# A change to a kernel

A Trainium2 kernel in raw Bass. Each change is traced through the code before it is run; then its result is given, and at the end why.

## The inputs

From the reference program:

~~~python
D_MODEL = 1024
BATCH = 1
SEQ = 256
DEPTH = 1
N_META = 16
CONV_DIM = 512
CONV_WIDTH = 31
N_HEADS = 8
QK_NOPE_DIM = 64
QK_ROPE_DIM = 32
QK_HEAD_DIM = QK_NOPE_DIM + QK_ROPE_DIM
V_HEAD_DIM = 64
Q_LORA_RANK = 256
KV_LORA_RANK = 128
ROPE_THETA = 10000.0
Q_BLOCK = 128
N_BRANCHES = 2
N_EXPERTS = 32
TOP_K = 4
D_FF = 1024
SWIGLU_LIMIT = 7.0
SWIGLU_ALPHA = 1.702
MOE_BLOCK = 256
NORM_EPS = 1e-6
NEG_INF = -1e30
COLS_CONV = 2 * CONV_DIM
COLS_Q = Q_LORA_RANK
COLS_KV = KV_LORA_RANK + QK_ROPE_DIM
COLS_GATE = N_BRANCHES * D_MODEL
IN_COLS = COLS_CONV + COLS_Q + COLS_KV + COLS_GATE
SPLITS = (COLS_CONV, COLS_CONV + COLS_Q, COLS_CONV + COLS_Q + COLS_KV)
kernel_name = 'hybrid_meta_conv_mla_moe_layer'
_drawn_inputs = setup_inputs
def setup_inputs(seed: int = 0) -> dict:
    key = jax.random.key(seed)
    ks = jax.random.split(key, 32)
    f32 = jnp.float32
    def w(k, shape, fan_in):
        return jax.random.normal(k, shape, f32) * (fan_in ** -0.5)
    def gain(k, shape):
        return 1.0 + 0.02 * jax.random.normal(k, shape, f32)
    def bias(k, shape, s=0.02):
        return s * jax.random.normal(k, shape, f32)
    Dp = DEPTH
    return {
        'x': jax.random.normal(ks[0], (BATCH, SEQ, D_MODEL), f32),
        'meta_tokens': jax.random.normal(ks[1], (N_META, D_MODEL), f32),
        'attn_norm_w': gain(ks[2], (Dp, D_MODEL)),
        'w_in': w(ks[3], (Dp, D_MODEL, IN_COLS), D_MODEL),
        'conv_dw_w': w(ks[4], (Dp, CONV_WIDTH, CONV_DIM), CONV_WIDTH),
        'conv_dw_b': bias(ks[5], (Dp, CONV_DIM)),
        'conv_ln_w': gain(ks[6], (Dp, CONV_DIM)),
        'conv_ln_b': bias(ks[7], (Dp, CONV_DIM)),
        'conv_pw2_w': w(ks[8], (Dp, CONV_DIM, D_MODEL), CONV_DIM),
        'q_a_norm_w': gain(ks[9], (Dp, Q_LORA_RANK)),
        'w_q_b': w(ks[10], (Dp, Q_LORA_RANK, N_HEADS * QK_HEAD_DIM), Q_LORA_RANK),
        'kv_a_norm_w': gain(ks[11], (Dp, KV_LORA_RANK)),
        'w_kv_b': w(ks[12], (Dp, KV_LORA_RANK, N_HEADS * (QK_NOPE_DIM + V_HEAD_DIM)), KV_LORA_RANK),
        'q_norm_w': gain(ks[13], (Dp, QK_HEAD_DIM)),
        'k_norm_w': gain(ks[14], (Dp, QK_HEAD_DIM)),
        'w_o_mla': w(ks[15], (Dp, N_HEADS * V_HEAD_DIM, D_MODEL), N_HEADS * V_HEAD_DIM),
        'gate_b': bias(ks[16], (Dp, COLS_GATE)),
        'w_out': w(ks[17], (Dp, D_MODEL, D_MODEL), D_MODEL),
        'ffn_norm_w': gain(ks[18], (Dp, D_MODEL)),
        'router_w': w(ks[19], (Dp, D_MODEL, N_EXPERTS), D_MODEL),
        'router_b': bias(ks[20], (Dp, N_EXPERTS), 0.01),
        'w_gate_up': w(ks[21], (Dp, N_EXPERTS, D_MODEL, 2 * D_FF), D_MODEL),
        'b_gate_up': bias(ks[22], (Dp, N_EXPERTS, 2 * D_FF)),
        'w_down': w(ks[23], (Dp, N_EXPERTS, D_FF, D_MODEL), D_FF),
        'b_down': bias(ks[24], (Dp, N_EXPERTS, D_MODEL)),
    }
def setup_inputs(seed=0):
    import zlib
    import numpy as np
    out = dict(_drawn_inputs(seed))
    spreads = {}
    factors = {'kv_a_norm_w': 3.008,
     'q_norm_w': 4.393,
     'k_norm_w': 3.296,
     'gate_b': 3.162,
     'b_gate_up': 5.309,
     'b_down': 6.093}
    for name, (base, spread) in spreads.items():
        noise = np.random.default_rng([zlib.crc32(name.encode()), seed]).standard_normal(out[name].shape)
        drawn = base * np.exp(spread * noise) if base else spread * noise
        out[name] = __import__('jax').numpy.asarray(drawn.astype(out[name].dtype))
    for name, factor in factors.items():
        out[name] = (out[name] * factor).astype(out[name].dtype)
    return out
~~~

## The kernel

This version passes the check below. Parts that the changes do not touch are left out, as marked.

~~~python
from contextlib import ExitStack
import numpy as np
import concourse.bass as bass
from concourse import mybir
F32 = mybir.dt.float32
BF16 = mybir.dt.bfloat16
I32 = mybir.dt.int32
U32 = mybir.dt.uint32
ALU = mybir.AluOpType
ACT = mybir.ActivationFunctionType
AX_X = mybir.AxisListType.X
P = 128
D = 1024
KD = D // P
SEQ = 256
# ... lines 16 to 18 left out
CT = CONV // P
TAPS = 31
PAD = TAPS - 1 - META
H = 8
NOPE, ROPE, VD = 64, 32, 64
# ... lines 24 to 29 left out
E = 32
TOPK = 4
FF = 1024
SLOTS = 64
EXTRA = SEQ * TOPK // SLOTS
GC, GR = 4, 2
DC, DR = 2, 4
PER, RING10 = GC + DC, 10
ROUND = 5
SIDE = [0, 1, 0, 1, 2]
# ... lines 40 to 43 left out
C_ID, C_ONE, C_TRI, C_MASK, C_IOTA, C_RK, C_RQ, C_SEL, C_END = 0, 128, 256, 384, 656, 913, 1009, 1073, 1105
R_ATTN, R_DWB, R_LNW, R_LNB, R_QA, R_KVA, R_GB, R_FFN, R_END = 0, 8, 12, 16, 20, 22, 23, 39, 47
def constants():
# ... lines 47 to 53 left out
    half = ROPE // 2
    inv = np.float32(10000.0) ** (-np.arange(half, dtype=np.float32) / np.float32(half))
    for col, first in [(C_RK, 0), (C_RK + 32, 128), (C_RK + 64, 256), (C_RQ, META), (C_RQ + 32, META + 128)]:
# ... lines 57 to 64 left out
def bank_plan():
    plan, turns = {}, [[] for _ in range(8)]
    def add(job, bank, release, value):
        plan[job] = (bank, len(turns[bank]), (release, value))
        turns[bank].append(job)
# ... lines 70 to 102 left out
        add(("ht",) + job, 7, "hT_ready" if i < 4 else "hT_last", i + 1 if i < 4 else 1)
    add(("lg", 0), 5, "logits_ready", 1)
    add(("rank", 0), 5, "rank_ready", 1)
# ... lines 106 to 124 stand in the diff
    with ctx:
        named = {}
        def sem(name):
            named[name] = ctx.enter_context(nc.semaphore(name))
            return named[name]
        GU, DN, W = 16384, 8192, 12248
        arena = ctx.enter_context(nc.sbuf_tensor("arena", [P, 2 * GU + DN + W], F32))
        psum = ctx.enter_context(nc.psum_tensor("psum", [P, 8, 512], F32))
        def words(at, n):
            return arena[:, at:at + n]
# ... lines 135 to 137 left out
        CHUNK = 4096
        slot_at = [A0 + CHUNK, A0 + 2 * CHUNK, A0, A0 + 3 * CHUNK, D0, D0 + CHUNK] + [B0 + CHUNK * c for c in range(4)]
        slot_gu = [grid(at, GR, 2 * FF) for at in slot_at]
        slot_dn = [grid(at, DR, D) for at in slot_at]
        RING = 6
        win = [grid(A0 + 2048 * s, KD, 256) for s in range(RING)]
        at = A0 + 2048 * RING
# ... lines 145 to 162 left out
        at = B0 + 8192
# ... lines 164 to 171 left out
        at = W0 + C_END
# ... lines 173 to 175 left out
        WB = at
# ... lines 177 to 181 left out
        tmp = words(at, 2304)
        prob = grid(at, 2, L); at += 2 * L
        sm = grid(at, 2, L); at += 2 * L
        probT = words(at, 4 * 5 * P).rearrange("p (b h k) -> p b h k", b=2, h=2); at += 4 * 5 * P
        assert at <= W0 + W
        idle = words(WB, SEQ)
        hT = grid(WB, KD, P)
# ... lines 189 to 195 stand in the diff
        ph_first = grid(at, 2, SLOTS); at += 2 * SLOTS
        tk = words(at, 512); at += 512
        def half_words(at):
# ... lines 199 to 212 stand in the diff
        g_s = words(at, 512); at += 512
        aT = grid(at, 4, P); at += 512
        a_s = words(at, 512); at += 512
# ... lines 216 to 221 stand in the diff
        def cols(i, n):
            return small[:, i:i + n]
        ssx, rsx, knc, qnc, knr, qnr, hs = cols(0, 3), cols(3, 3), cols(6, 1), cols(7, 1), cols(8, 32), cols(40, 32), \
# ... lines 225 to 232 left out
        rankp, gate, maskt = (cols(i, 64).rearrange("p (t e) -> p t e", t=2) for i in (128, 192, 256))
        ovf = cols(320, 16)
        ove, ovb = cols(336, 16).bitcast(I32), cols(352, 16).bitcast(I32)
        bank_full = [sem(f"bank_full{b}") for b in range(8)]
        dve_step, act_step, pool_step = sem("dve_step"), sem("act_step"), sem("pool_step")
        in_ident, in_const, in_attn, in_rows, in_cols = (sem(n) for n in ("in_ident", "in_const", "in_attn", "in_rows", "in_cols"))
        in_x = [sem(f"in_x{t}") for t in range(3)]
        in_win = [sem(f"in_win{s}") for s in range(RING)]
# ... lines 241 to 246 stand in the diff
                     "kraw_ready qraw_ready ksq_ready qsq_ready khvar_ready khroot_ready qhvar_ready qhroot_ready k_ready q_ready "
                     "kT_ready qT_ready max_ready exp_ready prob_ready probT_ready gT_ready gates_ready oT_ready conv_step "
# ... lines 249 to 255 stand in the diff
        S = type("Semaphores", (), named)
        block = ctx.enter_context(nc.Block())
        TR = [P, P, META]
        pieces = ["kv", "q"] + [("c", j) for j in range(CT)] + [("g", j) for j in range(8)]
        win_parts = {"kv": [(0, COL_KV, KVL + ROPE)], "q": [(0, COL_Q, QL)]}
        win_parts.update({("c", j): [(0, P * j, P), (P, CONV + P * j, P)] for j in range(CT)})
        win_parts.update({("g", j): [(0, COL_G + 256 * j, 256)] for j in range(8)})
        piece_at = {name: (i % RING, 16 * sum(len(win_parts[pieces[k]]) for k in range(i % RING, i + 1, RING)))
# ... lines 264 to 274 left out
        def _(sp):
            sp.dma_start(xpos[0:META, 2, :], x[2 * P - META:SEQ, :]).then_inc(in_x[2], 16)
            sp.dma_start(xpos[0:META, 0, :], a["meta_tokens"]).then_inc(in_x[0], 16)
            sp.dma_start(xpos[META:P, 0, :], x[0:P - META, :]).then_inc(in_x[0], 16)
            sp.dma_start(xpos[:, 1, :], x[P - META:2 * P - META, :]).then_inc(in_x[1], 16)
            def load_win(i):
                slot, name = i % RING, pieces[i]
                if i >= RING:
                    sp.wait_ge(*piece_used[pieces[i - RING]])
                src = w_in.rearrange("(k p) c -> p k c", p=P)
                for to, frm, n in win_parts[name]:
                    sp.dma_start(win[slot][:, :, to:to + n], src[:, :, frm:frm + n]).then_inc(in_win[slot], 16)
            for i in range(2):
                load_win(i)
            sp.dma_start(const[:, P:C_END], a["const"][:, P:C_END]).then_inc(in_const, 16)
            for i in range(2, 4):
                load_win(i)
            sp.dma_start(wkvb, a["w_kv_b"][0]).then_inc(in_wkvb, 16)
            sp.dma_start(wqb, a["w_q_b"][0].rearrange("(k p) c -> p k c", p=P)).then_inc(in_wqb, 16)
            for i in range(4, 10):
                load_win(i)
            sp.dma_start(wo, a["w_o_mla"][0].rearrange("(k p) c -> p k c", p=P)).then_inc(in_wo, 16)
            sp.dma_start(pw2, a["conv_pw2_w"][0].rearrange("(k p) c -> p k c", p=P)).then_inc(in_pw2, 16)
            for i in range(10, len(pieces)):
                load_win(i)
            def load(e, piece, slot):
                w = weights_gu if piece < GC else weights_dn
                src = w[e:e + 1] if isinstance(e, int) else w[bass.ds(e, 1)]
                if piece < GC:
                    src = src[:, piece * GR * P:(piece + 1) * GR * P, :]
                    if isinstance(e, int) and e == 0:
                        src = src.rearrange("a (j p) f -> p (a j) f", j=GR)
                    else:
                        src = src.rearrange("a (p j) f -> p (a j) f", j=GR)
                else:
                    h = piece - GC
                    src = src[:, h * DR * P:(h + 1) * DR * P, :].rearrange("a (p j) f -> p (a j) f", j=DR)
                to = slot_gu[slot] if piece < GC else slot_dn[slot]
                sp.dma_start(to, src).then_inc(in_slot[slot], 16)
            def load_last():
                src = weights_dn[E - 1, DR * P:2 * DR * P, :].rearrange("(p j) f -> p j f", j=DR)
                slot = (E * PER - 1) % RING10
                for j in range(DR):
                    sp.dma_start(slot_dn[slot][:, j, :], src[:, j, :]).then_inc(in_last[j], 16)
            def load_piece(k):
                load(*piece_number(k), k % RING10)
            sp.wait_ge(*piece_used["g", 3])
            load_piece(0)
            sp.wait_ge(*piece_used["g", 5])
            load_piece(1)
            sp.wait_ge(S.oT_ready, 4)
# ... lines 326 to 328 left out
            for t in range(2):
                sp.dma_start(h1[:, t, :], x[t * P:(t + 1) * P, :]).then_inc(in_res, 16)
            sp.dma_start(rwt, a["router_w"][0].rearrange("(k p) e -> p k e", p=P)).then_inc(in_router, 16)
            sp.dma_start(router_bias, a["router_b"][0].partition_broadcast(P)).then_inc(in_router, 16)
            for k in (2, 3):
                load_piece(k)
            sp.wait_ge(S.ymix_ready, 4)
            load_piece(4)
            sp.wait_ge(S.mix_ready, 4)
            for k in (5, 6, 7):
                load_piece(k)
# ... lines 340 to 354 stand in the diff
                with sp.Fori(0, count) as j:
# ... lines 356 to 364 stand in the diff
        @block.gpsimd
        def _(pool):
# ... lines 367 to 382 left out
            nc.gpsimd.memset(probT[:, :, :, 0:2 * P], 0.0).then_inc(S.zero_clear, 1)
            pool.wait_ge(S.oT_ready, 4)
# ... lines 385 to 395 stand in the diff
            def fill(job):
                bank, turn, _ = plan[job]
                if turn:
                    release, value = plan[turns[bank][turn - 1]][2]
                    pe.wait_ge(named[release], value)
                return psum[:, bank, :]
            def filled(job, ins):
                ins.then_inc(bank_full[plan[job][0]], 1)
# ... lines 404 to 424 left out
            def project(b, piece, c0, m, n0, n):
                slot, value = piece_at[piece]
                pe.wait_ge(in_win[slot], value)
# ... lines 428 to 504 left out
            def gate_tile(s, first, last):
                b = fill(("gate", s)) if first == 0 else psum[:, plan["gate", s][0], :]
                slot, value = piece_at["g", s // 2]
# ... lines 508 to 565 left out
            def total(t, c):
                return psum[:, 2 * t + c, :]
# ... lines 568 to 576 left out
            def turn_state(part):
                t, c, n = part
                pe.wait_ge(S.h1_ready, OUT_PARTS.index(part) + 1)
# ... lines 580 to 586 left out
            def router(t, first, last):
                if first == 0:
                    pe.wait_ge(S.router_ready, 1)
                    fill(("lg", t))
                for k in range(first, last):
                    ins = mm(small_bank[:, LG[t]:LG[t] + E], hT[:, k, :], rwt[:, k, :], start=(t == 0 and k == 0),
# ... lines 593 to 600 stand in the diff
            turn_state(OUT_PARTS[0])
            project_out(OUT_PARTS[2], 2, 5)
            turn_state(OUT_PARTS[1])
            project_out(OUT_PARTS[2], 5, KD)
            pe.wait_ge(S.hT_ready, 2)
            router(0, 0, KD)
# ... lines 607 to 613 left out
            filled(("rank", 0), mm(small_bank[:, RANK + E:RANK + 2 * E], ones, maskt[:, 0, :], start=False, stop=False,
                                   skip_group_check=True))
# ... lines 616 to 619 left out
            project_out(OUT_PARTS[4], 4, KD)
            pe.wait_ge(S.hT_ready, 4)
            router(1, 4, 6)
            def gather_first(t):
                pe.wait_ge(S.place_ready, t + 1)
                for k in range(KD):
                    last = mm(psum[:, 6, k * SLOTS:(k + 1) * SLOTS], h1[:, t, k * P:(k + 1) * P],
# ... lines 627 to 632 stand in the diff
            pe.wait_ge(S.mask_ready, 2)
# ... lines 634 to 650 stand in the diff
                pe.wait_ge(S.split_ready, 2 * GC)
                pe.wait_ge(S.sT_ready, n)
                for k in range(KD):
                    for t in range(2):
                        for part in range(3):
                            last = mm(X[:, k * SLOTS:(k + 1) * SLOTS], xn3[:, t, part, k * P:(k + 1) * P],
                                      ph[i][:, t, :], start=(t == 0 and part == 0), stop=(t == 1 and part == 2))
                last.then_inc(S.gathered, 1)
            def turn(n, i):
                pe.wait_ge(S.xe_ready, n + 1)
                pe.wait_ge(S.built, n + 1)
# ... lines 662 to 706 stand in the diff
                        pe.wait_ge(in_slot[slot], loads)
                    for j in range(DR):
                        if h and in_pieces:
# ... lines 710 to 716 stand in the diff
                pe.wait_ge(S.y_ready, n + 1)
                for t in range(2):
                    for c in range(2):
                        last = mm(total(t, c), sT[i][64 * c:64 * c + 64, t, :], y_s[64 * c:64 * c + 64, :],
                                  start=False, stop=False, skip_group_check=True)
                    last.then_inc(S.scattered if t else S.scattered0, 1)
            def landed(k, more=0):
                return k % RING10, 16 * (k // RING10 + 1) + more
            def gu_of(n, more=0):
                return [landed(gate_up_piece(n, c), more) for c in range(GC)]
            def dn_of(n, more=0):
# ... lines 728 to 762 stand in the diff
            with pe.If(count > 0):
                with pe.Fori(0, count) as j:
# ... lines 765 to 774 stand in the diff
            f = nc.scalar.activation
            def full(job):
                bank, turn, _ = plan[job]
                act.wait_ge(bank_full[bank], turn + 1)
                return psum[:, bank, :]
# ... lines 780 to 785 left out
            act.dma_start(ident, a["const"][:, C_ID:C_ID + P]).then_inc(in_ident, 16)
# ... lines 787 to 795 left out
            for i, t in enumerate((2, 0, 1)):
# ... lines 797 to 800 left out
                f(rsx[:, t:t + 1], ssx[:, t:t + 1], ACT.Sqrt, scale=1.0 / D, bias=eps).then_inc(S.xroot_ready, 1)
# ... lines 802 to 811 left out
            nc.scalar.copy(kpeT, full("kpe")[:, 0:L]).then_inc(S.kpe_ready, 1)
            b = full("par")
            nc.scalar.copy(par[:, R_DWB:R_END], b[:, R_DWB:R_END])
            nc.scalar.copy(dw, b[:, 128:128 + TAPS * CT]).then_inc(S.par_ready, 1)
# ... lines 816 to 818 left out
            def conv_gate(j):
                if j >= 2:
                    act.wait_ge(S.convin_ready, j - 1)
                f(sig[:, j % 2, :], full(("cg", j))[:, 0:L], ACT.Sigmoid).then_inc(S.csig_ready, 1)
# ... lines 823 to 829 left out
            for t in range(3):
                for c in range(2):
# ... lines 832 to 835 left out
                    nc.scalar.copy(v_heads, b[:, :, NOPE:NOPE + VD]).then_inc(S.v_ready, 1)
# ... lines 837 to 900 left out
            def square_sum(part):
                t, c, n = OUT_PARTS[part]
                act.wait_ge(S.h1_ready, part + 1)
                f(squares[:, 0:n], h1[:, t, c:c + n], ACT.Square, accum_out=ssq[:, part:part + 1]).then_inc(S.ssq_ready, 1)
            def turned_in(part):
                t, c, n = OUT_PARTS[part]
                b = full(("ht",) + OUT_PARTS[part])[:, 0:n]
                nc.scalar.copy(hT[:, c // P:(c + n) // P, :], b.rearrange("p (k n) -> p k n", n=P)).then_inc(S.hT_ready, 1)
            def root(t, part):
                act.wait_ge(S.ssq_ready, part + 1)
# ... lines 911 to 927 left out
            for t in range(2):
                act.wait_ge(S.bound_ready, t + 1)
                y = tk[:, E * t:E * (t + 1)]
                f(y, y, ACT.Exp, bias=tk[:, 124 + t:125 + t]).then_inc(S.exp_done, 1)
            def high_part(m):
                t, c = m // GC, m % GC
                f(xn3[:, t, 0, 256 * c:256 * (c + 1)].rearrange("p (j q) -> p j q", j=GR),
                  h1[:, t, 256 * c:256 * (c + 1)].rearrange("p (q j) -> p j q", j=GR), ACT.Copy, scale=rsh[:, t:t + 1]
                  ).then_inc(S.hi_ready, 1)
            def middle_part(m):
                t, c = m // GC, m % GC
                act.wait_ge(S.remains_ready, m + 1)
                nc.scalar.copy(xn3[:, t, 1, 256 * c:256 * (c + 1)], remains[:, m % 2, :]).then_inc(S.mid_ready, 1)
# ... lines 941 to 947 left out
            X, Y = psum[:, 6, :], psum[:, 7, :]
            def turned_out(n, i):
                act.wait_ge(S.turned, n + 1)
                nc.scalar.copy(sT[i], X[:, 0:2 * P].rearrange("p (t s) -> p t s", t=2)).then_inc(S.sT_ready, 1)
            def sigmoid(n):
                act.wait_ge(S.g_ready, n + 1)
                f(sg, g_s, ACT.Sigmoid, scale=ALPHA).then_inc(S.sg_ready, 1)
            def act_out(n):
                act.wait_ge(S.aT_done, n + 1)
                nc.scalar.copy(aT, Y.rearrange("p (c s) -> p c s", c=4)).then_inc(S.aT_ready, 1)
            def result_out(n, last_act=None):
# ... lines 959 to 980 stand in the diff
            act.wait_ge(S.overflow_ready, 1)
            count = act.value_load(ovni[0:1, :], min_val=0, max_val=EXTRA)
            with act.If(count > 0):
                with act.Fori(0, count) as j:
                    n = j + E
                    turned_out(n, 0)
                    sigmoid(n)
# ... lines 988 to 996 stand in the diff
            tt, ts, stt = nc.vector.tensor_tensor, nc.vector.tensor_scalar, nc.vector.scalar_tensor_tensor
            def link(ins):
# ... lines 999 to 1001 left out
            def full(job):
                bank, turn, _ = plan[job]
                dve.wait_ge(bank_full[bank], turn + 1)
                return psum[:, bank, :]
            def scaled(i, t):
# ... lines 1007 to 1009 left out
                for c in range(parts):
                    part = xpos[0:r, t, c * D // parts:(c + 1) * D // parts]
                    ts(part, part, rsx[0:r, t:t + 1], None, ALU.mult).then_inc(S.xs_ready, 1)
            def turned_in(job):
# ... lines 1014 to 1017 left out
                tt(hnT[:, 4 * c:4 * c + n, t * P:t * P + r], b, w, ALU.mult).then_inc(S.hn_ready, 1)
            scaled(0, 2)
            nc.vector.tensor_copy(par[:, R_ATTN:R_ATTN + KD], full("pa")[:, 0:KD]).then_inc(S.pa_ready, 1)
# ... lines 1021 to 1027 left out
            def conv_in(j):
                b = full(("ca", j))
                dve.wait_ge(S.csig_ready, j + 1)
                tt(hc[:, j, PAD:], b[:, 0:L], sig[:, j % 2, :], ALU.mult).then_inc(S.convin_ready, 1)
# ... lines 1032 to 1048 left out
            ts(rsb, full("ssk")[:, 0:L], 1.0 / KVL, EPS, ALU.mult, ALU.add).then_inc(S.lvar_ready, 1)
            ts(rsb2, full("ssq")[:, 0:SEQ], 1.0 / QL, EPS, ALU.mult, ALU.add).then_inc(S.lvar_ready, 1)
# ... lines 1051 to 1063 left out
            def rotary(y, tiles, nr, rope, sq_ready):
                n, half = tiles * H, ROPE // 2
# ... lines 1066 to 1074 left out
                part = [tmp[:, (2 + i) * n * half:(3 + i) * n * half].rearrange("p (t h d) -> p t h d", t=tiles, h=H)
# ... lines 1076 to 1107 left out
            for s in range(2 * H):
                h, t = s // 2, s % 2
                b = full(("s", s))
                first = C_MASK + (P if t == 0 else 0)
# ... lines 1112 to 1141 left out
            tt(acc, acc, rsb2.unsqueeze(1).to_broadcast([P, CT, SEQ]), ALU.mult).then_inc(S.lny_ready, 1)
            attention_mix(2)
            attention_mix(3)
            dve.wait_ge(S.ymix_ready, 4)
# ... lines 1146 to 1162 left out
            def out_part(i):
                t, c, n = OUT_PARTS[i]
                y = h1[:, t, c:c + n]
                tt(y, full(("ho",) + OUT_PARTS[i])[:, 0:n], y, ALU.add).then_inc(S.h1_ready, 1)
            def rest_of(to, part, add):
                dve.wait_ge(S.ssq_ready, part + 1)
# ... lines 1169 to 1189 left out
            def gates(t):
# ... lines 1191 to 1194 left out
                ts(gate[:, t, :], gate[:, t, :], inv4[:, t:t + 1], None, ALU.mult).then_inc(S.gate_ready, 1)
            def columns(base):
                return iota[:, 1:1 + SLOTS] if isinstance(base, int) else iota[:, bass.ds(base, SLOTS)]
            def build_rows(e, i, t, base):
                col = slice(e, e + 1) if isinstance(e, int) else bass.ds(e, 1)
                return ts(ph[i][:, t, :], columns(base), rankp[:, t, col], None, ALU.is_equal)
# ... lines 1201 to 1239 stand in the diff
            out_part(1)
            out_part(2)
            link(rest_of(1, 2, EPS))
# ... lines 1243 to 1245 left out
            first = SIDE[-1]
# ... lines 1247 to 1250 left out
            nc.vector.tensor_copy(hT[:, 6:8, :], full(("ht",) + OUT_PARTS[4])[:, 0:2 * P].rearrange("p (k n) -> p k n", k=2)
                                  ).then_inc(S.hT_last, 1)
            scores_of(1)
            bounds(1)
# ... lines 1255 to 1269 stand in the diff
                if m >= 2:
                    dve.wait_ge(S.split_ready, m - 1)
                stt(remains[:, m % 2, :].rearrange("p (j q) -> p j q", j=GR),
                    h1[:, t, 256 * c:256 * (c + 1)].rearrange("p (q j) -> p j q", j=GR), rsh[:, t:t + 1],
                    xn3[:, t, 0, 256 * c:256 * (c + 1)].rearrange("p (j q) -> p j q", j=GR), ALU.mult, ALU.subtract
                    ).then_inc(S.remains_ready, 1)
            def low_part(m):
                t, c = m // GC, m % GC
                dve.wait_ge(S.mid_ready, m + 1)
                tt(xn3[:, t, 2, 256 * c:256 * (c + 1)], remains[:, m % 2, :], xn3[:, t, 1, 256 * c:256 * (c + 1)],
                   ALU.subtract).then_inc(S.split_ready, 1)
# ... lines 1281 to 1288 left out
            dve.wait_ge(S.cnt_ready, 1)
# ... lines 1290 to 1300 left out
            link(tt(turns1, turns1, turns2, ALU.add))
            link(ts(turns2, turns1, float(SLOTS), float(SLOTS + 1), ALU.mult, ALU.add))
            link(stt(ovf, turns1, -32.0, ovf, ALU.mult, ALU.add))
            nc.vector.tensor_copy(ove, ovf)
            nc.vector.tensor_copy(ovb, turns2)
            nc.vector.tensor_copy(ovni, ovn).then_inc(S.overflow_ready, 1)
# ... lines 1307 to 1329 stand in the diff
def kernel(**inputs):
    import concourse.bacc as bacc
    from concourse.bass_utils import run_bass_kernel_spmd
# ... lines 1333 to 1341 left out
~~~

## The check

Each version is built for the chip and then run in the instruction-level simulator with its race detector on. The run must end, and the outputs must be finite and agree with the reference within bounds. A version can fail by a data race, a semaphore race, a deadlock, NaN or inf, wrong values, a read of memory that it has not written, or a refusal by the build. The simulator fills memory that was never written with NaN and refuses most reads of bytes that still belong to an earlier tile.

## Change 1, to the kernel above

~~~diff
--- before.py
+++ after.py
@@ -106,19 +106,21 @@
     add(("lg", 1), 5, "logits_ready", 2)
     add(("rank", 1), 5, "rank_ready", 2)
     add("cnt", 7, "cnt_ready", 1)
-    add("gt", 7, "gateT_ready", 1)
     return plan, turns
 def gate_up_piece(n, c):
+    if n == E - 1:
+        return PER * n + c
     return PER * n - 2 + c if n else c
 def down_piece(n, h):
-    return PER * n + 8 + h if n < E - 1 else PER * E - 2 + h
+    if n >= E - 2:
+        return PER * n + 4 + h
+    return PER * n + 8 + h
+ORDER = {gate_up_piece(n, c): (n, c) for n in range(E) for c in range(GC)}
+ORDER.update({down_piece(n, h): (n, GC + h) for n in range(E) for h in range(DC)})
 def piece_number(k):
-    if k < GC:
-        return 0, k
-    if k >= PER * E - 2:
-        return E - 1, GC + k - (PER * E - 2)
-    n, off = (k + 2) // PER, (k + 2) % PER
-    return (n, off) if off < GC else (n - 1, off)
+    return ORDER[k]
+def piece_use(n, h):
+    return down_piece(n, h) + 1
 def layer(nc, a, out):
     plan, turns = bank_plan()
     ctx = ExitStack()
@@ -189,7 +191,7 @@
         mixT = grid(WB + 1024, KD, SEQ)
         h1 = grid(WB + 3072, 2, D)
         at = WB + 5248
-        bdown = words(at, D); at += D
+        at += D
         biasgu = words(at, FF); at += FF
         ov_s = words(at, 320)
         rwt = grid(at, KD, E); at += KD * E
@@ -199,14 +201,14 @@
             return words(at, 64).bitcast(BF16).rearrange("p (t s) -> p t s", t=2)
         wp = [grid(at, 2, P), grid(WB + 5248, 2, P), grid(at + 256, 2, P)]; at += 512
         ph = [half_words(at), half_words(WB + 5120), half_words(at + 64)]; at += 128
-        pick = [words(at, 64), words(WB + 5184, 64), words(at + 64, 64)]; at += 128
+        pick = [words(at, 64), words(WB + 5184, 64), rwt[:, 0:2, :].rearrange("p k e -> p (k e)"),
+                rwt[:, 2:4, :].rearrange("p k e -> p (k e)"), words(at + 64, 64)]; at += 128
         xe = [grid(at, KD, SLOTS), grid(WB + 5504, KD, SLOTS), grid(at + 512, KD, SLOTS)]; at += 1024
         sT = [grid(at, 2, P), grid(WB + 6016, 2, P), grid(at + 256, 2, P)]; at += 512
         fnw = words(at, KD); at += KD
         assert at <= W0 + W
         squares = xe[0].rearrange("p k s -> p (k s)")
         router_bias = tk[:, 384:384 + E]
-        gateT = tk[:, 128:384]
         xn3 = words(WB, 3072).bitcast(BF16).rearrange("p (t s d) -> p t s d", t=2, s=3)
         remains = xe[0].rearrange("p k s -> p (k s)").rearrange("p (b n) -> p b n", b=2)
         at = WB + 3072
@@ -216,6 +218,7 @@
         y_s = words(at, 512); at += 512
         sg = y_s
         ysb = grid(slot_at[2], 4, 512)
+        x_end = words(slot_at[3], D)
         ident, ones = const[:, C_ID:C_ID + P], const[:, C_ONE:C_ONE + P]
         tri, iota = const[:, C_TRI:C_TRI + P], const[:, C_IOTA:C_IOTA + 257]
         sel = const[:, C_SEL:C_SEL + E]
@@ -241,6 +244,7 @@
         in_wqb, in_wkvb, in_wo, in_pw2 = sem("in_wqb"), sem("in_wkvb"), sem("in_wo"), sem("in_pw2")
         in_wout, in_res, in_router, in_bias = sem("in_wout"), sem("in_res"), sem("in_router"), sem("in_bias")
         in_slot = [sem(f"in_slot{i}") for i in range(RING10)]
+        in_end = sem("in_end")
         in_last = [sem(f"in_last{j}") for j in range(DR)]
         for name in ("cols_clear pads_clear zero_clear pa_ready par_ready hn_act xss_ready xroot_ready xs_ready hn_ready "
                      "squares kpe_ready lvar_ready lroot_ready lat_ready csig_ready convin_ready v_ready "
@@ -249,7 +253,7 @@
                      "lnsum_ready lncent_ready lnsq_ready lnvar_ready lnroot_ready lny_ready silu_ready ymix_ready mix_ready "
                      "h1_ready ssq_ready rest_ready h1root_ready hT_ready hT_last "
                      "router_ready logits_ready bound_ready exp_done mask_ready rank_ready place_ready "
-                     "hi_ready remains_ready mid_ready split_ready cnt_ready gate_ready gateT_ready overflow_ready used built gathered "
+                     "hi_ready remains_ready mid_ready split_ready cnt_ready gate_ready overflow_ready used built gathered "
                      "xe_half xe_ready turned sT_ready g_ready a_step sg_ready act_ready aT_done aT_ready y_ready scattered0 scattered "
                      "fin_act fin_dve stored").split():
             sem(name)
@@ -340,15 +344,20 @@
             for k in (8, 9):
                 sp.wait_ge(S.h1_ready, 3 if k == 8 else 5)
                 load_piece(k)
-            with sp.Fori(0, (E - 2) // ROUND) as it:
+            rounds = (E - 2) // ROUND - 1
+            with sp.Fori(0, rounds) as it:
                 for k in range(RING10, RING10 + ROUND * PER):
                     e, piece = piece_number(k)
                     sp.wait_ge(S.used, ROUND * PER * it + (k - RING10 + 1))
                     load(ROUND * it + e, piece, k % RING10)
-            sp.wait_ge(S.used, PER * E - 2 - RING10 + 1)
-            load_piece(PER * E - 2)
-            sp.wait_ge(S.used, PER * E - 1 - RING10 + 1)
-            load_last()
+            for k in range(RING10 + ROUND * PER * rounds, PER * E):
+                sp.wait_ge(S.used, k - RING10 + 1)
+                if k < PER * E - 1:
+                    load_piece(k)
+                else:
+                    load_last()
+            sp.wait_ge(S.used, piece_use(E - 3, DC - 1))
+            sp.dma_start(x_end, x[0:P, :]).then_inc(in_end, 16)
             sp.wait_ge(S.overflow_ready, 1)
             count = sp.value_load(ovni[0:1, :], min_val=0, max_val=EXTRA)
             with sp.If(count > 0):
@@ -356,9 +365,9 @@
                     e = sp.value_load(ove[0:1, bass.ds(j, 1)], min_val=0, max_val=E - 1)
                     sp.wait_ge(S.used, PER * j + PER * E)
                     for piece in range(PER):
-                        load(e, piece, piece)
+                        load(e, piece, GC + piece)
             for i in range(4):
-                sp.wait_ge(S.fin_act if i < 2 else S.fin_dve, i % 2 + 1)
+                sp.wait_ge(*((S.fin_act, 1) if i == 2 else (S.fin_dve, min(i + 1, 3))))
                 sp.dma_start(out[0, (i // 2) * P:(i // 2 + 1) * P, (i % 2) * 512:(i % 2 + 1) * 512], ysb[:, i, :]
                              ).then_inc(S.stored, 16)
             sp.wait_ge(S.stored, 64)
@@ -385,11 +394,11 @@
             for o in range(2):
                 pool.dma_start(biasgu[E * o:E * (o + 1), :], a["b_gate_up"][0][:, FF * o:FF * (o + 1)]
                                ).then_inc(in_bias, 16)
+                pool.dma_start(biasgu[E * (2 + o):E * (3 + o), 0:512], a["b_down"][0][:, 512 * o:512 * (o + 1)]
+                               ).then_inc(in_bias, 16)
             with nc.allow_non_contiguous_dma(reason="the norm's weight in the order of the experts' rows"):
                 pool.dma_start(fnw.rearrange("p (c j) -> p c j", j=GR),
                                a["ffn_norm_w"][0].rearrange("(c p j) -> p c j", c=GC, j=GR)).then_inc(in_bias, 16)
-            pool.wait_ge(S.ymix_ready, 4)
-            pool.dma_start(bdown[0:E, :], a["b_down"][0]).then_inc(in_bias, 16)
         @block.tensor
         def _(pe):
             mm = nc.tensor.matmul
@@ -593,8 +602,9 @@
                              stop=(k == KD - 1), skip_group_check=True)
                 if last == KD:
                     filled(("lg", t), ins)
-            def residual(t, c):
-                mm(total(t, c), ident, h1[:, t, c * 512:(c + 1) * 512], start=True, stop=False, skip_group_check=True)
+            def residual(t, c, first, last):
+                mm(total(t, c)[:, first:last], ident, h1[:, t, c * 512 + first:c * 512 + last], start=(first == 0), stop=False,
+                   skip_group_check=True)
             project_out(OUT_PARTS[0], 0, KD)
             project_out(OUT_PARTS[1], 0, KD)
             project_out(OUT_PARTS[2], 0, 2)
@@ -627,6 +637,7 @@
                               ph_first[:, t, :], start=(t == 0 and k == 0), stop=(t == 1), skip_group_check=True)
                 return last
             turn_state(OUT_PARTS[4])
+            residual(1, 0, 0, 256)
             pe.wait_ge(S.hT_last, 1)
             router(1, 6, KD)
             gather_first(0)
@@ -634,17 +645,15 @@
             fill(("rank", 1))
             filled(("rank", 1), mm(small_bank[:, RANK + E:RANK + 2 * E], tri, maskt[:, 1, :], start=False, stop=True,
                                    skip_group_check=True))
+            b = fill("cnt")[:, 0:E]
+            mm(b, ones, maskt[:, 0, :], start=True, stop=False)
+            filled("cnt", mm(b, ones, maskt[:, 1, :], start=False, stop=True))
+            residual(1, 0, 256, 512)
             gather_first(1).then_inc(S.gathered, 1)
+            residual(1, 1, 0, 512)
             def free(bank):
                 release, value = plan[turns[bank][-1]][2]
                 pe.wait_ge(named[release], value)
-            def down_biases():
-                pe.wait_ge(S.gateT_ready, 1)
-                pe.wait_ge(in_bias, 64)
-                for t in range(2):
-                    for c in range(2):
-                        mm(total(t, c), gateT[0:E, t * P:(t + 1) * P], bdown[0:E, c * 512:(c + 1) * 512],
-                           start=False, stop=False, skip_group_check=True)
             G, U, X, Y = (psum[:, bank, :] for bank in range(4, 8))
             def gather(n, i):
                 pe.wait_ge(S.built, n + 1)
@@ -662,45 +671,42 @@
                 for t in range(2):
                     last = nc.tensor.transpose(X[:, t * P:(t + 1) * P], wp[i][:, t, :], ident)
                 last.then_inc(S.turned, 1)
-            def biases(i, first):
+            def biases(n, p, first):
+                if first:
+                    pe.wait_ge(S.built, n + 1)
+                    pe.wait_ge(S.g_ready, n)
+                    pe.wait_ge(S.a_step, 2 * n - 1)
                 for half in range(2):
                     for o, b in ((0, G), (1, U)):
-                        last = mm(b[64 * half:64 * half + 64, :], pick[i][E * o:E * (o + 1), :],
+                        last = mm(b[64 * half:64 * half + 64, :], pick[p][E * o:E * (o + 1), :],
                                   biasgu[E * o:E * (o + 1), half * 512:half * 512 + 512], start=first, stop=not first)
                 return last
-            def gate_up(n, i, pieces, bias_last=False):
-                if not bias_last:
-                    biases(i, True)
-                    pe.wait_ge(S.xe_ready, n + 1)
+            def gate_up_part(i, c, piece, first=False, last_stops=True):
+                slot, loads = piece
+                pe.wait_ge(in_slot[slot], loads)
+                for j in range(GR):
+                    k = GR * c + j
+                    for o, b in ((0, G), (FF, U)):
+                        for half in range(2):
+                            last = mm(b[64 * half:64 * half + 64, :], xe[i][:, k, :],
+                                      slot_gu[slot][:, j, o + half * 512:o + half * 512 + 512],
+                                      start=(k == 0 and first), stop=(k == KD - 1 and last_stops))
+                return last
+            def gate_up(n, i, pieces):
+                pe.wait_ge(S.xe_ready, n + 1)
                 for c in range(GC):
-                    if bias_last:
-                        pe.wait_ge(*((S.xe_half, 1) if c == 0 else (S.xe_ready, 1)))
-                    if bias_last and c == GC - 1:
-                        for t in range(2):
-                            for part in range(2):
-                                residual(t, part)
-                    slot, loads = pieces[c]
-                    pe.wait_ge(in_slot[slot], loads)
-                    for j in range(GR):
-                        k = GR * c + j
-                        for o, b in ((0, G), (FF, U)):
-                            for half in range(2):
-                                last = mm(b[64 * half:64 * half + 64, :], xe[i][:, k, :],
-                                          slot_gu[slot][:, j, o + half * 512:o + half * 512 + 512],
-                                          start=(k == 0 and bias_last), stop=(k == KD - 1 and not bias_last))
-                    if c == GC - 1 and bias_last:
-                        pe.wait_ge(S.built, 1)
-                        pe.wait_ge(in_bias, 64)
-                        last = biases(i, False)
-                    last.then_inc(S.used, 1)
+                    gate_up_part(i, c, pieces[c]).then_inc(S.used, 1)
             def turn_act(n):
                 pe.wait_ge(S.act_ready, n + 1)
                 cols_of = a_s.rearrange("p (q j) -> p j q", j=DR)
                 for j in range(DR):
                     last = nc.tensor.transpose(Y[:, j * P:(j + 1) * P], cols_of[:, j, :], ident)
                 last.then_inc(S.aT_done, 1)
-            def down(n, pieces, in_pieces=False):
+            def down(n, p, pieces, in_pieces=False):
                 pe.wait_ge(S.aT_ready, n + 1)
+                for c in range(2):
+                    rows_of = slice(E * (2 + c), E * (3 + c))
+                    mm(Y[64 * c:64 * c + 64, :], pick[p][rows_of, :], biasgu[rows_of, 0:512], start=True, stop=False)
                 for h in range(DC):
                     slot, loads = pieces[h]
                     if h == 0 or not in_pieces:
@@ -710,7 +716,7 @@
                             pe.wait_ge(in_last[j], 16)
                         for c in range(2):
                             last = mm(Y[64 * c:64 * c + 64, :], aT[:, j, 64 * h:64 * h + 64],
-                                      slot_dn[slot][:, j, c * 512:(c + 1) * 512], start=(h == 0 and j == 0),
+                                      slot_dn[slot][:, j, c * 512:(c + 1) * 512], start=False,
                                       stop=(h == DC - 1 and j == DR - 1))
                     last.then_inc(S.used, 1)
             def scatter(n, i):
@@ -728,35 +734,41 @@
                 return [landed(down_piece(n, h), more) for h in range(DC)]
             free(4)
             free(5)
-            gate_up(0, SIDE[-1], gu_of(0), bias_last=True)
-            b = fill("cnt")[:, 0:E]
-            mm(b, ones, maskt[:, 0, :], start=True, stop=False)
-            filled("cnt", mm(b, ones, maskt[:, 1, :], start=False, stop=True))
-            turn(0, SIDE[-1])
-            pe.wait_ge(S.gate_ready, 2)
-            b = fill("gt")
-            for t in range(2):
-                last = nc.tensor.transpose(b[0:E, t * P:(t + 1) * P], gate[:, t, :], ident)
-            filled("gt", last)
-            down_biases()
+            first = SIDE[-1]
+            for c in range(GC):
+                pe.wait_ge(*((S.xe_half, 1) if c == 0 else (S.xe_ready, 1)))
+                if c == GC - 1:
+                    turn(0, first)
+                last = gate_up_part(first, c, gu_of(0)[c], first=True, last_stops=False)
+                if c == GC - 1:
+                    pe.wait_ge(S.built, 1)
+                    pe.wait_ge(in_bias, 80)
+                    last = biases(0, ROUND - 1, False)
+                last.then_inc(S.used, 1)
             gather(1, SIDE[0])
-            turn(1, SIDE[0])
-            turn_act(0)
+            biases(1, 0, True)
             with pe.Fori(0, (E - 2) // ROUND) as it:
                 more = 16 * (ROUND * PER // RING10) * it
                 for u in range(ROUND):
                     n, after = ROUND * it + (1 + u), SIDE[(u + 1) % ROUND]
                     gate_up(n, SIDE[u], gu_of(1 + u, more))
+                    turn(n, SIDE[u])
+                    turn_act(n - 1)
                     gather(n + 1, after)
-                    down(n - 1, dn_of(u, more))
+                    down(n - 1, (u - 1) % ROUND, dn_of(u, more))
+                    biases(n + 1, (u + 1) % ROUND, True)
                     scatter(n - 1, SIDE[u - 1])
-                    turn(n + 1, after)
-                    turn_act(n)
-            gate_up(E - 1, SIDE[0], gu_of(E - 1))
-            down(E - 2, dn_of(E - 2))
-            scatter(E - 2, SIDE[-1])
+            turn_act(E - 2)
+            down(E - 2, ROUND - 1, dn_of(E - 2))
+            pe.wait_ge(S.xe_ready, E)
+            for c in range(GC):
+                gate_up_part(SIDE[0], c, gu_of(E - 1)[c]).then_inc(S.used, 1)
+                if c == 0:
+                    scatter(E - 2, SIDE[-1])
+                if c == 1:
+                    turn(E - 1, SIDE[0])
             turn_act(E - 1)
-            down(E - 1, dn_of(E - 1), in_pieces=True)
+            down(E - 1, 0, dn_of(E - 1), in_pieces=True)
             scatter(E - 1, SIDE[0])
             pe.wait_ge(S.overflow_ready, 1)
             count = pe.value_load(ovni[0:1, :], min_val=0, max_val=EXTRA)
@@ -765,10 +777,11 @@
                     n = j + E
                     gather(n, 0)
                     turn(n, 0)
-                    pieces = [(k, 16 * ((PER * E - 2 - k) // RING10 + 2) + 16 * j) for k in range(PER)]
+                    pieces = [(GC + k, 16 * ((PER * E - 1) // RING10 + 1) + 16 * j) for k in range(PER)]
+                    biases(n, 0, True)
                     gate_up(n, 0, pieces[0:GC])
                     turn_act(n)
-                    down(n, pieces[GC:PER])
+                    down(n, 0, pieces[GC:PER])
                     scatter(n, 0)
         @block.scalar
         def _(act):
@@ -959,22 +972,21 @@
                 if last_act is not None:
                     act.wait_ge(S.act_ready, last_act + 1)
                 nc.scalar.copy(y_s, Y).then_inc(S.y_ready, 1)
+            turned_out(0, SIDE[-1])
             sigmoid(0)
-            turned_out(0, SIDE[-1])
-            nc.scalar.copy(gateT[0:E, :], full("gt")[0:E, 0:SEQ]).then_inc(S.gateT_ready, 1)
-            turned_out(1, SIDE[0])
-            act_out(0)
             with act.Fori(0, (E - 2) // ROUND) as it:
                 for u in range(ROUND):
                     n = ROUND * it + (1 + u)
+                    turned_out(n, SIDE[u])
                     sigmoid(n)
+                    act_out(n - 1)
                     act.wait_ge(S.used, PER * n + 4)
                     result_out(n - 1, n)
-                    turned_out(n + 1, SIDE[(u + 1) % ROUND])
-                    act_out(n)
+            act_out(E - 2)
+            act.wait_ge(S.used, PER * (E - 1))
+            result_out(E - 2, E - 2)
+            turned_out(E - 1, SIDE[0])
             sigmoid(E - 1)
-            act.wait_ge(S.used, PER * (E - 1) + 4)
-            result_out(E - 2, E - 1)
             act_out(E - 1)
             act.wait_ge(S.used, PER * E)
             result_out(E - 1)
@@ -988,9 +1000,8 @@
                     act_out(n)
                     act.wait_ge(S.used, PER * n + PER)
                     result_out(n)
-            act.wait_ge(S.scattered0, count + E)
-            for i in range(2):
-                nc.scalar.copy(ysb[:, i, :], psum[:, i, :]).then_inc(S.fin_act, 1)
+            act.wait_ge(S.scattered, count + E)
+            nc.scalar.copy(ysb[:, 2, :], psum[:, 2, :]).then_inc(S.fin_act, 1)
         @block.vector
         def _(dve):
             chain = [0]
@@ -1201,39 +1212,42 @@
             def build_first(t):
                 ts(ph_first[:, t, :], columns(0), rankp[:, t, 0:1], rsh[:, t:t + 1], ALU.is_equal, ALU.mult
                    ).then_inc(S.place_ready, 1)
-            def build_rest(e, i, base):
+            def build_rest(e, i, p, base):
                 col = slice(e, e + 1) if isinstance(e, int) else bass.ds(e, 1)
                 for t in range(2):
                     ts(wp[i][:, t, :].rearrange("p (c s) -> p c s", c=2),
                        columns(base).unsqueeze(1).to_broadcast([P, 2, SLOTS]), rankp[:, t, col], gate[:, t, col],
                        ALU.is_equal, ALU.mult)
-                nc.vector.tensor_copy(pick[i][0:2 * E, :], sel[0:2 * E, col].to_broadcast([2 * E, SLOTS])
-                                      ).then_inc(S.built, 1)
-            def build(e, i, base):
+                nc.vector.tensor_copy(pick[p], sel[:, col].to_broadcast([P, SLOTS])).then_inc(S.built, 1)
+            def build(e, i, p, base):
                 for t in range(2):
                     build_rows(e, i, t, base)
-                build_rest(e, i, base)
+                build_rest(e, i, p, base)
             G, U, X = psum[:, 4, :], psum[:, 5, :], psum[:, 6, :]
             def rows_out(i, first, last, fnw=fnw):
                 n = last - first
                 return tt(xe[i][:, first:last, :], X[:, first * SLOTS:last * SLOTS].rearrange("p (k s) -> p k s", k=n),
                           fnw[:, first:last].unsqueeze(2).to_broadcast([P, n, SLOTS]), ALU.mult)
             counts = ov_s[:, 0:E]
+            def rows_of(n, i):
+                dve.wait_ge(S.gathered, n + 1)
+                rows_out(i, 0, KD).then_inc(S.xe_ready, 1)
             def activations(n, used, after=None, first=False):
                 dve.wait_ge(S.used, used)
                 ts(g_s, G, LIMIT, None, ALU.min).then_inc(S.g_ready, 1)
+                if not first:
+                    dve.wait_ge(S.aT_done, n)
                 ts(a_s, U, LIMIT, -LIMIT, ALU.min, ALU.max).then_inc(S.a_step, 1)
                 if first:
-                    nc.vector.tensor_copy(counts, full("cnt")[:, 0:E]).then_inc(S.cnt_ready, 1)
+                    rows_of(1, after)
                 dve.wait_ge(S.g_ready, n + 1)
                 dve.wait_ge(S.a_step, 2 * n + 1)
                 stt(a_s, a_s, 1.0, g_s, ALU.add, ALU.mult).then_inc(S.a_step, 1)
                 dve.wait_ge(S.a_step, 2 * n + 2)
                 dve.wait_ge(S.sg_ready, n + 1)
                 tt(a_s, a_s, sg, ALU.mult).then_inc(S.act_ready, 1)
-                if after is not None:
-                    dve.wait_ge(S.gathered, n + 2)
-                    rows_out(after, 0, KD).then_inc(S.xe_ready, 1)
+                if after is not None and not first:
+                    rows_of(n + 1, after)
             dve.wait_ge(in_res, 32)
             out_part(0)
             rest_of(0, 0, EPS).then_inc(S.rest_ready, 1)
@@ -1255,15 +1269,16 @@
             placed(1)
             build_first(1)
             gates(0)
-            dve.wait_ge(in_bias, 64)
+            dve.wait_ge(in_bias, 80)
             dve.wait_ge(S.gathered, 1)
             natural = par[:, R_FFN:R_FFN + KD]
             rows_out(first, 0, GR, natural).then_inc(S.xe_half, 1)
             rows_out(first, GR, KD, natural).then_inc(S.xe_ready, 1)
             gates(1)
             dve.wait_ge(S.gate_ready, 2)
-            build_rest(0, first, 0)
-            build(1, SIDE[0], 0)
+            build_rest(0, first, ROUND - 1, 0)
+            build(1, SIDE[0], 0, 0)
+            nc.vector.tensor_copy(counts, full("cnt")[:, 0:E]).then_inc(S.cnt_ready, 1)
             def remains_of(m):
                 t, c = m // GC, m % GC
                 dve.wait_ge(S.hi_ready, m + 1)
@@ -1307,23 +1322,26 @@
             with dve.Fori(0, (E - 2) // ROUND) as it:
                 for u in range(ROUND):
                     after = SIDE[(u + 1) % ROUND]
-                    build(ROUND * it + (2 + u), after, 0)
+                    build(ROUND * it + (2 + u), after, (u + 1) % ROUND, 0)
                     n = ROUND * it + (1 + u)
                     activations(n, PER * n + 2, after)
-            activations(E - 1, PER * (E - 1) + 2)
+            activations(E - 1, PER * (E - 1) + 4)
             dve.wait_ge(S.overflow_ready, 1)
             count = dve.value_load(ovni[0:1, :], min_val=0, max_val=EXTRA)
             with dve.If(count > 0):
                 with dve.Fori(0, count) as j:
                     e = dve.value_load(ove[0:1, bass.ds(j, 1)], min_val=0, max_val=E - 1)
                     base = dve.value_load(ovb[0:1, bass.ds(j, 1)], min_val=0, max_val=256 - SLOTS + 1)
-                    build(e, 0, base)
+                    build(e, 0, 0, base)
                     dve.wait_ge(S.gathered, j + E + 1)
                     rows_out(0, 0, KD).then_inc(S.xe_ready, 1)
                     activations(j + E, PER * j + PER * E + GC)
+            dve.wait_ge(S.scattered0, count + E)
+            dve.wait_ge(in_end, 16)
+            for i in range(2):
+                tt(ysb[:, i, :], psum[:, i, :], x_end[:, 512 * i:512 * (i + 1)], ALU.add).then_inc(S.fin_dve, 1)
             dve.wait_ge(S.scattered, count + E)
-            for i in range(2):
-                nc.vector.tensor_copy(ysb[:, 2 + i, :], psum[:, 2 + i, :]).then_inc(S.fin_dve, 1)
+            nc.vector.tensor_copy(ysb[:, 3, :], psum[:, 3, :]).then_inc(S.fin_dve, 1)
 _INS = ["x", "meta_tokens", "attn_norm_w", "w_in", "conv_dw_w", "conv_dw_b", "conv_ln_w", "conv_ln_b", "conv_pw2_w",
         "q_a_norm_w", "w_q_b", "kv_a_norm_w", "w_kv_b", "q_norm_w", "k_norm_w", "w_o_mla", "gate_b", "w_out",
         "ffn_norm_w", "router_w", "router_b", "w_gate_up", "b_gate_up", "w_down", "b_down"]
~~~

### Trace

1. Hunks in order.
- `bank_plan`: job "gt" leaves bank 7. Pieces are renumbered for n = 30, 31; `ORDER` and `piece_use` are new.
- Layout: `bdown` and `gateT` go. `pick` grows to five buffers, two aliasing `rwt`. `x_end` aliases `slot_at[3]`; `in_end` is new.
- SP: 5 rounds plus an unrolled tail, the `x_end` load, overflow slots 4 to 9, new store waits.
- Pool: `b_down` goes to `biasgu` partitions 64 to 127, columns 0:512; `in_bias` reaches 80.
- PE: `residual` covers only t = 1, split by columns; "cnt" moves earlier; `biases` takes three waits; `down` is seeded by a bias matmul in bank 7; the loop is reordered.
- ACT: reordered; the final copy is bank 2 only.
- DVE: `pick[p]` is built on 128 partitions from `sel`; new `aT_done` wait; the final adds `x_end` to banks 0 and 1.

2. Numbering. Gate-up pieces: n=0 → 0..3, n=1 → 4..7, n=30 → 178..181, n=31 → 186..189. Down pieces: n=0 → 8, 9; n=29 → 182, 183; n=30 → 184, 185; n=31 → 190, 191. All of 0..191 appear once. PE consumes them in this order, so `used` = k+1 after piece k. The SP loop covers k = 10..159 and the tail starts at 10+30·5 = 160. Loop indices stay below n = 26, where e advances by 5 per 30 pieces.

3. Waits on `used`. DVE `PER*n+2`: n=1 gives 8, after piece 7. The last is 6·31+4 = 190, after piece 189. ACT `PER*n+4`: n=1 gives 10, after piece 9. `PER*(E-1)` = 186 follows piece 185. Overflow slots 4..9: slot 4 takes k = 4..184 and slot 9 takes k = 9..189, 19 loads each; the first extra load gives 16·20, and `16*(191//10+1)` = 320 agrees.

4. `x_end` and `ysb`. Slot 3 last holds piece 183; `piece_use(29,1)` = 184 is reached after its matmuls. The tail has already waited for 191−9 = 182, and overflow now avoids slot 3. `ysb` is slot 2 (piece 182), written after `scattered0` ≥ 32+count. Stores: i=0 → `fin_dve` 1, i=1 → 2, i=2 → `fin_act` 1, i=3 → 3, matching the writers. ACT reads bank 2 while DVE reads banks 0, 1, 3: distinct banks.

5. Bank 7 and "cnt". PE `fill("cnt")` waits `hT_last` 1, already waited on. The DVE copy follows `build(1)`. The next writer of bank 7 is `turn_act(0)`, which waits `act_ready` 1, raised by DVE later than that copy. In the loop, `down(n-1)` waits `aT_ready` n, after ACT read Y; `turn_act(n)` follows `scatter(n-1)`, which waits `y_ready` n. Bank 7 is ordered.

6. Bank 6 and deadlock. `turn(0)` waits `xe_ready` 1 and `built` 1, neither needing later PE work in the printed lines. `gather(1)` waits `sT_ready` 1, which ACT now raises first. `biases(1,0,True)` waits `g_ready` 1 and `a_step` 1, both after DVE's reads of G and U. In trip n: `gather(n+1)` waits `sT_ready` n+1 from `turned_out(n)`; DVE `activations(n)` waits `aT_done` n from `turn_act(n-1)`, issued before `gather`; `sg_ready` n+1 needs `g_ready` and, ahead of it on ACT, `turned_out(n)`, whose `turn(n)` PE also issues before `gather`. `result_out(n-1, n)` waits `act_ready` n+1, which does not depend on `scatter`. No cycle. `turn(n)` follows `xe_ready` n+1, after DVE's read of X.

7. `sg = y_s`: is `sigmoid(n)` ordered after `scatter(n-2)`? `g_ready` n+1 needs `used` from `gate_up(n)`, which follows `scatter(n-2)` on PE; the Trainium skill, TensorE page, states matmuls complete in program order. At the tail, `sigmoid(31)` needs `used` 190, raised after `scatter(30)` at c == 0.

8. `pick` lifetimes. Expert m uses pick (m−1) mod 5; expert 0 uses 4. `build(6)` rewrites pick 0, last read by `down(1)` in trip 2; DVE has by then waited for `used` of `gate_up(4)`. Expert 5 rewrites pick 4 after `down(0)` in trip 1, covered by `used` of `gate_up(3)`. The `rwt` aliases are first written by `build(3)`, long after `router(1,6,KD)`. `wp[0]` for expert 3 is built after `rows_of(2)` waits `gathered` 3, which follows `turn(1)`. `sel` partitions 64..127 come from left-out lines of `constants`, so their values cannot be traced.

9. `residual(1,0,0,256)` has `start=True` in bank 2, and `residual(1,0,256,512)` has `start=False`. The Trainium skill, PSUM page, states that `first_mm` clears the bits of the whole bank and that a later matmul overwrites where they are clear, so the second half lands correctly. What frees bank 2 at this earlier point stands in left-out lines.

10. Seed of banks 0 and 1. The old code ran `residual(t, part)` for t = 0 and 1 with `start=True`, from `h1`. The new calls are all `residual(1, …)`. `scatter` adds into `total(0,c)` with `start=False`, so it accumulates on whatever the banks hold where bits are set. The end adds `x_end` = `x[0:P]`. Does this still give h1 + experts? `out_part` computes `h1 = full(("ho",)+part) + h1`, with `h1` loaded from `x[t*P:(t+1)*P]`. So h1 = projection + x. If the "ho" jobs of t = 0 sit in banks 0 and 1, columns aligned, with no later `start=True` there, the banks hold the projection with bits set and the sum is exact. The bank assignment is in lines 70 to 102, left out. The printed `turn_state` jobs use bank 7, router and rank bank 5, gathers bank 6, so no printed job disturbs banks 0 and 1. The first scatter follows `h1_ready` through the gathers, so DVE's read is done.

11. Operand legality. `down` seeds: c=0 uses partitions 64..95 for `pick` and `biasgu`, output at Y partitions 0..63; c=1 uses partitions 96..127, output at 64..127. The Trainium skill, TensorE page, allows tile positions at 0, 32, 64 and 96. These are different row tiles writing bank 7, in different quadrants: 0, 1 against 2, 3. The next matmul, full-row `aT[:, j, 0:64]` into Y[0:64], shares bank and quadrants with the c=0 seed and uses another tiling; no semaphore orders them. The collision measured on the PSUM page concerns row tiles of one tiling mode in the same bank and quadrant, which neither pair is. `biasgu[64:128, 0:512]` is fully written by the two new DMAs; `in_bias` counts 5·16 = 80, reached before `biases(0)`. The final `tt` has one PSUM input, which is legal.

12. Weighing. No printed line yields a certain fault: counts, slots and waits agree, and no cycle appears. The open points are the contents of banks 0 and 1 (wrong values), `sel` rows 64..127, and the row-tile seeds in bank 7 (race or refusal). The riskiest traced new access is the `x_end` DMA into slot 3, closed by `sp.wait_ge(S.used, piece_use(E - 3, DC - 1))` and `dve.wait_ge(in_end, 16)`. The forecast is a pass, with moderate confidence.

Verdict before the run: it passes the check (chance of passing: 62 in 100).

### Result

The version passed the check.

## Why change 1 passed

A near version failed with a data race:

~~~text
PsumBankConflict: PSUM bank conflict (core 0): DVE READ(psum) and the earlier Activation READ(psum) both use PSUM bank 3, partitions 0-31, and nothing orders them: the earlier instruction is Activation instruction #300 and engine DVE is only synchronized with Activation instructions through #297.
Prior Instruction I-2903 : ACT TensorCopy wait:S[scattered]>=R[Activation_tmp_2896] out=[dt.float32@arena_set+1792:[[53208, 128], [1, 256]]] in=[dt.float32@psum_set+1792:[[4096, 128], [1, 256]]]  update:S[fin_act]++1
[cut]
~~~

From that version to this one (the hunks that bear on the fault; 6 others are left out):

~~~diff
--- before.py
+++ after.py
@@ -650,7 +649,7 @@
             mm(b, ones, maskt[:, 0, :], start=True, stop=False)
             filled("cnt", mm(b, ones, maskt[:, 1, :], start=False, stop=True))
-            residual(0, 0)
+            residual(1, 0, 256, 512)
             gather_first(1).then_inc(S.gathered, 1)
-            residual(0, 1)
+            residual(1, 1, 0, 512)
             def free(bank):
                 release, value = plan[turns[bank][-1]][2]
@@ -1002,9 +1001,6 @@
                     act.wait_ge(S.used, PER * n + PER)
                     result_out(n)
-            act.wait_ge(S.scattered0, count + E)
-            for i in range(2):
-                nc.scalar.copy(ysb[:, i, :], psum[:, i, :]).then_inc(S.fin_act, 1)
             act.wait_ge(S.scattered, count + E)
-            nc.scalar.copy(ysb[:, 3, 256:512], psum[:, 3, 256:512]).then_inc(S.fin_act, 1)
+            nc.scalar.copy(ysb[:, 2, :], psum[:, 2, :]).then_inc(S.fin_act, 1)
         @block.vector
         def _(dve):
~~~

The final evacuation, where ACT and DVE read the four total banks with no semaphore between them, was the easiest place to break. The rule comes from the Trainium skill, PSUM page: two engines on the same bank and 32-partition quadrant collide, read against read included, even on disjoint columns.

The near version split bank 3 by columns. ACT ran `nc.scalar.copy(ysb[:, 3, 256:512], psum[:, 3, 256:512])`, which is I-2903 in the message: offset 1792 = 3·512 + 256, 256 elements, waiting on `scattered`. The DVE read is named only by its bank, 3, and partitions 0-31; its line in the near version is not printed. ACT waited on `S.scattered` at `count + E`, and the message states that nothing orders the two reads: DVE is synchronized with ACT only through instruction #297, and the copy is #300.

This version gives each bank one reader. ACT copies `psum[:, 2, :]`. DVE reads `psum[:, i, :]` for i = 0, 1 and then `psum[:, 3, :]`. ACT's earlier read of bank 7 ends before `scatter`, which waits on `y_ready`. The store waits follow the new writers: `fin_dve` 1, 2, 3 for i = 0, 1, 3, and `fin_act` 1 for i = 2.

A chip run is not run. By the skill page, the near version's split would raise a collision there if the two reads of bank 3 run at the same time.

The trace in hindsight. Step 4 decided it: "ACT reads bank 2 while DVE reads banks 0, 1, 3: distinct banks", with the store waits matched to their writers. One statement is false on recount: step 2 says the SP loop's indices stay below n = 26, but k = 154..157 are the gate-up pieces of n = 26 (6·26 − 2 = 154), so they reach 26. That is still short of the renumbered experts 30 and 31, so the step's conclusion stands.

Steps 8, 9 and 10 rested on left-out lines: `sel` rows 64..127, the release of bank 2, and the banks of the "ho" jobs. The pass settles all three for the simulator: values agree and no race is reported. Step 11's row-tile seeds in bank 7 built and raised no conflict in the simulator; their behaviour on the chip is not run. Step 12 named the `x_end` load as the riskiest access, while the near version failed at the bank split that step 4 closed.

To carry over. When the final PSUM evacuation is redistributed between ScalarE and VectorE, list the bank each engine reads after its last wait. Two engines on one bank and quadrant need an ordering between them, even for reads of disjoint columns.
